# A change to a kernel

A Trainium2 kernel in raw Bass. Each change is traced through the code before it is run; then its result is given, and at the end why.

## The inputs

From the reference program:

~~~python
D_MODEL = 1024
BATCH = 1
SEQ = 256
DEPTH = 2
HEAD_DIM = 64
SCALE = HEAD_DIM ** -0.5
ROPE_THETA = 10000.0
NORM_EPS = 1e-5
BAND = 128
A_HEADS = 8
A_KV_HEADS = 2
A_GROUP = A_HEADS // A_KV_HEADS
CMP_BLOCK = 32
CMP_STRIDE = 16
CMP_HIDDEN = 256
SEL_BLOCK = 64
SEL_TOPK = 16
NSA_WINDOW = 512
NSA_QBLOCK = 64
N_BRANCH = 3
B_HEADS = 8
B_KV_HEADS = 2
B_GROUP = B_HEADS // B_KV_HEADS
B_WINDOW = 128
C_HEADS = 16
C_PATTERNS = ((128, 1), (512, 4), (2048, 16))
A_Q = A_HEADS * HEAD_DIM
A_KV = A_KV_HEADS * HEAD_DIM
A_GATES = A_HEADS * N_BRANCH
B_Q = B_HEADS * HEAD_DIM
B_KV = B_KV_HEADS * HEAD_DIM
EVEN_IN = A_Q + 6 * A_KV + A_GATES + B_Q + 2 * B_KV
EVEN_MIX = A_Q + B_Q
ODD_IN = 3 * C_HEADS * HEAD_DIM
ODD_MIX = C_HEADS * HEAD_DIM
FFN_HIDDEN = -(-8 * D_MODEL // (3 * 256)) * 256
N_EVEN = (DEPTH + 1) // 2
N_ODD = DEPTH // 2
D_HEAD = 64
GRID_W = 64
Q_BLOCK = 128
RMS_EPS = 1e-6
H_A = D_MODEL // (2 * D_HEAD)
WIN_R = 8
WIN_C = 16
H_B = D_MODEL // (2 * D_HEAD)
def setup_inputs(seed=0):
    out = dict(first_inputs(seed))
    for name, value in second_inputs(seed + 1).items():
        if name != "x":
            out[name + "_2"] = value
    return out
def setup_inputs(seed=0):
    import zlib
    import numpy as np
    out = dict(_drawn_inputs(seed))
    spreads = {}
    factors = {'attn_norm': 4.511,
     'final_norm': 2.747,
     'cmp_pe_k': 8.0,
     'cmp_pe_v': 7.512,
     'sinks': 6.771,
     'gq_a_2': 6.423,
     'gk_a_2': 6.609,
     'rpb_a_2': 3.394,
     'gq_b_2': 8.0,
     'gk_b_2': 8.0,
     'g_cq_2': 8.0,
     'g_ckv_2': 5.942,
     'gq_c_2': 8.0,
     'gk_c_2': 8.0,
     'gq_d_2': 13.576,
     'lam_q1_2': 36.768,
     'lam_k1_2': 64.0,
     'lam_q2_2': 2.699,
     'lam_k2_2': 37.957,
     'gk_d_2': 4.001,
     'g_sub_d_2': 8.0}
    for name, (base, spread) in spreads.items():
        noise = np.random.default_rng([zlib.crc32(name.encode()), seed]).standard_normal(out[name].shape)
        drawn = base * np.exp(spread * noise) if base else spread * noise
        out[name] = __import__('jax').numpy.asarray(drawn.astype(out[name].dtype))
    for name, factor in factors.items():
        out[name] = (out[name] * factor).astype(out[name].dtype)
    return out
~~~

## The kernel

This version passes the check below. Parts that the changes do not touch are left out, as marked.

~~~python
import numpy as np
import concourse.bass as bass
from concourse import mybir
from contextlib import ExitStack
F32 = mybir.dt.float32
F32R = mybir.dt.float32r
BF16 = mybir.dt.bfloat16
ALU = mybir.AluOpType
ACT = mybir.ActivationFunctionType
AX = mybir.AxisListType
P = 128
T = 256
NT = T // P
D = 1024
KT = D // P
HD = 64
SCALE = HD ** -0.5
FFN = 2816
FT = FFN // P
NEG = -1.0e30
EPS_1, EPS_2 = 1e-5, 1e-6
MLA_D = 96
LAM_INIT = 0.8 - 0.6 * float(np.exp(-0.3))
CMP = T // 16 - 1
UNIT = 1024
RING = 8
AHEAD = 4
def cut(lo, hi):
    return [(a, min(512, hi - a)) for a in range(lo, hi, 512)]
COLS = {
# ... lines 31 to 41 left out
    def chunk(name, c, tiles, width):
        per = max(k for k in (1, 2, 4, 8) if k * width <= UNIT and tiles % k == 0)
        for k in range(0, tiles, per):
            out.append((name, c, k, per, width))
    def projection(name, which=None):
        tok, feat = COLS[name]
        for c, (_, w) in enumerate(tok + feat):
            if which is None or c in which:
                chunk(name, c, KT, w)
    def ffn(layer):
        for c in range(FT // 2):
            chunk(f"gu{layer}", c, KT, 512)
        for c in range(FT):
            chunk(f"down{layer}", c, 1, D)
# ... lines 56 to 71 left out
UNITS = stream()
FIRST, LAST = {}, {}
# ... lines 74 to 88 left out
NORM_HI = {"norm0": 0, "norm1": 4, "norm2": 8, "norm3": 12, "norm5": 16, "norm6": 20}
STAGES = ("attn0", "attn1", "attn2", "attn3")
INST0 = {"attn0": 0, "attn1": 24, "attn2": 40, "attn3": 56}
PAIR0 = {"attn0": 0, "attn1": 8, "attn2": 16, "attn3": 24}
LAG = 2
TAIL = 4
# ... lines 95 to 99 left out
TABLE_COLS = _c
# ... lines 101 to 106 left out
GAIN_COLS = _c
def net(nc, a, out):
    ctx = ExitStack()
    sems = {}
    def sem(name):
        if name not in sems:
            sems[name] = ctx.enter_context(nc.semaphore(name))
        return sems[name]
    BASE = 16896
    cursor = [BASE]
    def place(name, shape, dtype=F32, at=None):
        size = 2 if dtype == BF16 else 4
        for n in shape[1:]:
            size *= n
        where = cursor[0] if at is None else at
        t = nc.alloc_sbuf_tensor_at(name, shape, dtype, offset=where)
        if at is None:
            cursor[0] = where + (size + 31) // 32 * 32
        return t
# ... lines 126 to 132 left out
    table = place("table", [P, TABLE_COLS])
    gains = place("gains", [P, GAIN_COLS])
# ... lines 135 to 140 left out
    w2 = place("w2", [P, 2, 192])
    pe_sb = place("pe_sb", [P, 2, 16])
    gsub = place("gsub", [P, 1])
# ... lines 144 to 149 left out
    hA = place("hA", [P, NT, D])
# ... lines 151 to 165 left out
    ps = ctx.enter_context(nc.psum_tensor("ps", [P, 8, 512], F32))
    TB, OB, SUM = 4, 6, 3
    OF = (SUM, 0)
    tab = lambda n: table[:, TAB[n][0]:TAB[n][0] + TAB[n][1]]
    ident = tab("ident")
    rt = lambda n, w: tab(n).rearrange("p (t s d) -> p t s d", t=NT, s=2, d=w)
    rope, rope_q, rope_ax = rt("rope", HD), rt("rope_q", HD), rt("rope_ax", HD)
# ... lines 173 to 178 left out
    z0, z1, z2, z3 = zw(2072), zw(3072), zw(2304), zw(1952)
    gT = z[:, 4608:6656].rearrange("p (k t) -> p k t", k=KT)
    heads = lambda ap, w=HD: ap.rearrange("p t (h d) -> p t h d", d=w)
# ... lines 182 to 240 left out
    LANDED = []
    for n in range(len(UNITS)):
        LANDED.append((LANDED[n - RING] if n >= RING else 0) + 16 * len(unit_parts(n)))
    def halves(n):
        _, _, _, ks, w = UNITS[n]
        return tuple(t[:, n % RING, 0:ks * w].rearrange("p (k n) -> p k n", k=ks) for t in (w_hi, w_lo))
    PREP = {
# ... lines 248 to 256 left out
    BLOCK = {s: {key: n for n, key in enumerate(blocks)} for s, blocks in PREP.items()}
    def source(kind, i, t):
        if kind in ("cmp", "ks", "kw", "bk"):
            h = {"cmp": 0, "ks": 4, "kw": 6, "bk": 8}[kind] + i
            return extra[:, t * 1280 + h * P:t * 1280 + (h + 1) * P]
        if kind == "kb":
            return extra[:, 3072 + (t * 2 + i) * P:3072 + (t * 2 + i + 1) * P]
        w, buf, lo = {"qp": (P, z0, 0), "qr": (P, hA, 0), "bq": (P, z0, 1304), "q": (P, z1, 0), "k": (P, z1, 1024),
                      "qa": (P, z2, 0), "ka": (P, z2, 512), "qb": (P, z2, 1536), "qd": (P, z3, 416),
                      "kd": (P, z3, 928), "qc": (MLA_D, lo_q, 0), "kc": (MLA_D, hA, 0)}[kind]
        return buf[:, t, lo + i * w:lo + (i + 1) * w]
    def pair_row(stage, kind, h):
        lo = HD * (h % 2)
        return reg[lo:lo + HD, BLOCK[stage][kind, h // 2], :]
    def dup_row(stage, kind, h, like):
        lo = HD * (like % 2)
        return reg[lo:lo + HD, BLOCK[stage][kind, h], :]
    def mask_passes(m):
        return lambda t: [(ident_b[:, :], mask_b[:, m, P * t:P * t + P * (t + 1)])]
    def count_passes(t):
        return [(ident_r[:, :], logc[:, part, P * t:P * t + P * (t + 1)]) for part in range(2)]
    def bias_passes(h):
        def f(t):
            row = bias_na[:, h, 2 - 2 * t, 63:64]
            return [(ident, bass.AP(row.tensor, row.offset, [row.ap[0], [64, 4], [-1, 64]]))]
        return f
    def instances(stage):
        out = []
        if stage == "attn0":
            for h in range(8):
                for br, (kk, vlo) in enumerate((("ks", 896), ("kw", 1152))):
                    out.append(dict(q=pair_row("prep0", "qr", h), k=dup_row("prep0", kk, h // 4, h),
                                    bias=mask_passes(0), v=(z0, vlo + HD * (h // 4), HD), causal=True, half=h % 2,
                                    pair=h // 2, first=False, last=br == 1, gate=(h, br + 1)))
            for h in range(8):
                out.append(dict(q=pair_row("prep0", "bq", h), k=dup_row("prep0", "bk", h // 4, h),
                                bias=mask_passes(1), v=(z0, 1944 + HD * (h // 4), HD), causal=True, half=h % 2,
                                pair=4 + h // 2, first=True, last=True, sink=h))
        if stage == "attn1":
# ... lines 296 to 318 left out
    INST = {s: instances(s) for s in STAGES}
# ... lines 320 to 323 left out
    def inst_pair(stage, e):
        return PAIR0[stage] + INST[stage][e]["pair"]
    def gated(stage, e):
        return stage == "attn2" or stage == "attn3" and e >= 8
    def prods(stage, p):
        return p - PAIR0["attn2"] + 1 if stage == "attn2" else 8 + p - PAIR0["attn3"] - 3
    def lows(p):
        return p + 1 if p < 24 else p - 3
    def mix_tile(stage, p):
        k = p - PAIR0[stage]
        return k if stage != "attn3" else (k + 4) % 8
    def bank_taken(p):
        if p < 16:
            return mix_lo, lows(p)
        if 24 <= p < 28:
            return mix_hi, p + 1
        return mix_prod, prods("attn2" if p < 24 else "attn3", p)
    def column(kt, t, causal):
        if causal:
            return {(0, 0): 0, (0, 1): P, (1, 1): 2 * P}[kt, t]
        return kt * T + t * P
    def next_units(stage):
        return FIRST[{"attn0": "w_out_e", "attn1": "w_out_o", "attn2": "w_out_e_2", "attn3": "w_out_o_2"}[stage], 0]
    POOL_UNITS = [(next_units("attn0"), next_units("attn0") + RING)]
    POOL_UNITS += [(next_units(st) + AHEAD, next_units(st) + RING) for st in STAGES[1:]]
    NORM_G = [("attn_norm", 0), ("ffn_norm", 0), ("attn_norm", 1), ("ffn_norm", 1), ("final_norm", 0),
              ("norm_e_2", 0), ("norm_o_2", 0)]
    def norm_dst(stage):
        def f(buf, k):
            t, k4 = k // 2, 4 * (k % 2)
            return buf[:, k4:k4 + 4, t * P:(t + 1) * P]
        return f
# ... lines 356 to 372 left out
    def _(pool):
        g = nc.gpsimd
        chain = [0]
        def link(ins):
            chain[0] += 1
            ins.then_inc(sem("pool_chain"), 1)
            pool.wait_ge(sem("pool_chain"), chain[0])
        def power(name, o, i, n):
            pool.wait_ge(sem(name + "_ms"), 1)
            g.tensor_tensor(o, i, halfs[:, 0:n], ALU.pow).then_inc(sem(name + "_rstd"), 1)
        def split(n):
            lo, hi = POOL_UNITS[n]
            pool.wait_ge(lo_ready, lo)
            for u in range(lo, hi):
                pool.wait_ge(hi_ready, u + 1)
                size = UNITS[u][3] * UNITS[u][4]
                g.tensor_tensor(w_lo[:, u % RING, 0:size], w_raw[:, u % RING, 0:size],
                                w_hi[:, u % RING, 0:size].bitcast(F32), ALU.subtract).then_inc(lo_ready, 1)
        def norm_power(k):
            for t in range(NT):
                pool.wait_ge(sem(f"norm{k}_ms"), t + 1)
                g.tensor_tensor(rstd[:, t:t + 1], ms[:, t:t + 1], halfs[:, 0:1], ALU.pow)\
                 .then_inc(sem(f"norm{k}_rstd"), 1)
        link(g.memset(halfs, -0.5))
        norm_power(0)
        g.memset(extra[:, 2560:3072], 0.0).then_inc(sem("zeros"), 1)
        pool.wait_ge(t_filled, FILL["norm0"] + 4)
        g.memset(hA[:, :, 512:1024], 0.0).then_inc(sem("zeros"), 1)
        for t in range(NT):
            pool.wait_ge(acc_free[t], DENSE["w_in_e"] + 2)
            src = z0[:, t, 512:768].rearrange("p (h d) -> p h d", d=HD)
            for c in range(2):
                ins = g.tensor_copy(kd[:, t, 0:4, c, :], src)
        ins.then_inc(sem("cmp_dup"), 1)
        split(0)
        norm_power(1)
        norm_power(2)
        split(1)
        norm_power(3)
        for t in range(NT):
            for k in (4, 5):
                pool.wait_ge(sem(f"norm{k}_ms"), t + 1)
                g.tensor_tensor(rstd[:, t:t + 1], ms[:, t:t + 1], halfs[:, 0:1], ALU.pow)\
                 .then_inc(sem(f"norm{k}_rstd"), 1)
        rp = a["rpb_a_2"]
        n_bias = 0
        for half in range(2):
            for u in range(6):
                dr = u - 2 - half
                src = bass.AP(rp.tensor, rp.offset + (dr + 7) * 31 + 15 - 63, [[1, 64], [15 * 31, 8], [1, 64]])
                pool.dma_start(bias_na[64 * half:64 * half + 64, :, u, :], src).then_inc(sem("bias_in"), 16)
                n_bias += 16
        pool.wait_ge(sem("bias_in"), n_bias)
        def window(h):
            for half in range(2):
                part = bias_na[64 * half:64 * half + 64, h]
                lo = part[:, :, 16:64]
                link(g.affine_select(out=lo, in_=lo, compare_op=ALU.is_ge, fill=NEG, base=8 + 47,
                                     pattern=[[0, 6], [-1, 48]], channel_multiplier=-1))
                hi = part[:, :, 0:48]
                link(g.affine_select(out=hi, in_=hi, compare_op=ALU.is_ge, fill=NEG, base=7 - 63,
                                     pattern=[[0, 6], [1, 48]], channel_multiplier=1))
            pool.sem_inc(sem("bias_ready"), 1)
        power("qa", hrs[:, 0:16], hss[:, 0:16], 16)
        window(0)
# ... lines 438 to 450 left out
        split(3)
        pool.wait_ge(sem("gsub_ready"), 1)
        for t in range(NT):
            pool.wait_ge(acc_free[t], DENSE["gate_o"] + 4)
        gd = gT[:, 4:8, :].rearrange("p (f h) t -> p f (h t)", f=2)
        link(g.tensor_scalar(gd, gd, gsub[:, 0:1], None, ALU.mult))
        for hf in range(2):
            pool.wait_ge(mix_hi, PAIR0["attn3"] + 2 * hf + 2)
            if hf == 0:
                link(g.memset(ones, 1.0))
            link(g.tensor_tensor(od_sq[:, hf, :], odp[:, hf, :], odp[:, hf, :], ALU.mult))
            pool.sem_inc(sem("od_sq"), 1)
        pool.wait_ge(sem("od_ms"), 1)
        g.tensor_tensor(od_rstd, od_rstd, halfs[:, 0:8], ALU.pow).then_inc(sem("od_rstd"), 1)
        g.tensor_tensor(odp, odp, gd, ALU.mult).then_inc(sem("od_gated"), 1)
    @block.scalar
    def _(act):
        n = nc.scalar
        split_to = [0]
        def split(upto):
            for u in range(split_to[0], min(upto, len(UNITS))):
                act.wait_ge(slot_full[u % RING], LANDED[u])
                if u >= RING:
                    act.wait_ge(units_used, u - RING + 1)
                size = UNITS[u][3] * UNITS[u][4]
                n.activation(w_hi[:, u % RING, 0:size], w_raw[:, u % RING, 0:size], ACT.Copy).then_inc(hi_ready, 1)
            split_to[0] = max(split_to[0], min(upto, len(UNITS)))
        def load_gain(k, wait, dst=None):
            name, r = NORM_G[k]
            src = a[name][r:r + 1, :] if name != "final_norm" else a[name].rearrange("(o n) -> o n", o=1)
            if wait is not None:
                act.wait_ge(sem(f"norm{wait}_h"), 4)
            act.dma_start(gb[:, :] if dst is None else dst, src.partition_broadcast(P))\
               .then_inc(sem(f"gain{k}_in"), 16)
        def square(k, t, c, ready, count):
            act.wait_ge(ready, count)
            cols = slice(c * 512, c * 512 + 512)
            n.activation(hA[:, t, cols], x[:, t, cols], ACT.Square, scale=D ** -0.5,
                         accum_out=ss[:, 2 * t + c:2 * t + c + 1]).then_inc(sem(f"norm{k}_ss"), 1)
        def squares_out(name, k):
            for c in range(2):
                for t in range(NT):
                    square(k, t, c, acc_free[t], DENSE[name] + c + 1)
        def squares_down(layer, k):
            for t in range(NT):
                for c in range(2):
                    square(k, t, c, acc_free[t], DENSE[f"down{layer}"] + c + 1)
        def norm_high(stage):
            for k in range(4):
                f = FILL[stage] + k
                act.wait_ge(t_filled, f + 1)
                n.activation(norm_dst(stage)(hT_hi, k), ps[:, TB + f % 2, :].rearrange("p (b t) -> p b t", b=4),
                             ACT.Copy).then_inc(t_hi, 1)
        def drain(stage, fills):
            for k in fills:
                f = FILL[stage] + k
                if f % 2 == 0:
                    act.wait_ge(t_filled, f + 1)
                    rows = MLA_D if stage == "prep3" and k >= 4 else P
                    n.activation(reg[0:rows, 2 * k:2 * k + 2, :].rearrange("p b t -> p (b t)"),
                                 ps[0:rows, TB, :], ACT.Copy).then_inc(t_drained[0], 1)
        def take(name, c, dst, dense=None, done=None):
            d = DENSE[name] + c if dense is None else dense
            act.wait_ge(units_used, done)
            lo, w = dst[1:]
            n.activation(dst[0][:, 0, lo:lo + w], ps[:, 2 * (d % 2), 0:w], ACT.Copy).then_inc(acc_free[0], 1)
        def chunk(name, c, buf):
            done = LAST[name, c]
            split(done + AHEAD)
            take(name, c, (buf, *COLS[name][0][c]), done=done)
        def gate_chunks(name, which, dense):
            for g, c in enumerate(which):
                done = LAST[name, c]
                split(done + AHEAD)
                act.wait_ge(units_used, done)
                for b in range(4):
                    d = dense + 2 * g + b // 2
                    n.activation(gT[:, 4 * g + b, :], ps[:, 2 * (d % 2) + b % 2, 0:T], ACT.Silu)\
                     .then_inc(acc_free[b % 2], 1)
# ... lines 530 to 571 left out
                e = s - LAG - (3 if gated(stage, s - LAG - 3) else 2)
                if 0 <= e < len(inst) and inst[e]["ends"]:
                    mix_high(stage, e)
                if s >= 3 and s % 2:
                    split(base + min(RING, (0 if stage == "attn0" else AHEAD) + (s - 1) // 2))
                if stage == "attn3" and s in (18, 19):
                    hf = s - 18
                    act.wait_ge(sem("od_normed"), hf + 1)
                    n.activation(hT_hi[:, 4 + 2 * hf:6 + 2 * hf, :].rearrange("p h t -> p (h t)"), odp[:, hf, :],
                                 ACT.Copy).then_inc(sem("od_hi"), 1)
        def mix_high(stage, e):
            p = inst_pair(stage, e)
            if stage in ("attn0", "attn1"):
                act.wait_ge(pv_done, INST0[stage] + e + 1)
                src = ps[:, OB + p % 2, 0:T]
            elif stage == "attn3" and p - PAIR0[stage] < 4:
                k = p - PAIR0[stage]
                act.wait_ge(pv_done, INST0[stage] + e + 1)
                n.activation(od[:, k, :], ps[:, OB + p % 2, 0:T], ACT.Copy).then_inc(mix_hi, 1)
                return
            else:
                act.wait_ge(mix_prod, prods(stage, p))
                src = tmp[:, (p % 2) * T:(p % 2) * T + T]
            n.activation(hT_hi[:, mix_tile(stage, p), :], src, ACT.Copy).then_inc(mix_hi, 1)
        act.dma_start(table[:, :], a["tables"]).then_inc(sem("table_in"), 16)
        load_gain(0, None)
        act.dma_start(gains[:, :], a["gains"].partition_broadcast(P)).then_inc(sem("gains_in"), 16)
        for s, name in ((0, "cmp_k_w2"), (1, "cmp_k_w2"), (2, "cmp_v_w2")):
            act.dma_start(w2[:, :, s * 64:s * 64 + 64], a[name][0].rearrange("(f p) n -> p f n", p=P))\
               .then_inc(sem("small_in"), 16)
        act.dma_start(pe_sb[:, 0, :], a["cmp_pe_k"]).then_inc(sem("small_in"), 16)
        act.dma_start(pe_sb[:, 1, :], a["cmp_pe_v"]).then_inc(sem("small_in"), 16)
        act.dma_start(gsub[:, :], a["g_sub_d_2"].rearrange("o n -> n o")).then_inc(sem("small_in"), 16)
        for t in range(NT):
            for c in range(2):
                square(0, t, c, sem(f"x{t}_in"), 16)
        split(4)
        act.wait_ge(sem("table_in"), 16)
        n.activation(ident_b[:, :], ident, ACT.Copy)
        n.activation(ident_r[:, :], ident, ACT.Copy)
        n.activation(mask_b[:, :, :], masks[:, 0:2, :], ACT.Copy)
        n.activation(logc[:, 0, :], masks[:, 2, :], ACT.Copy).then_inc(sem("narrow"), 1)
        norm_high("norm0")
        load_gain(1, 0)
        chunk("w_in_e", 0, z0)
        chunk("w_in_e", 1, z0)
        drain("prep0", range(0, 4))
        chunk("w_in_e", 2, z0)
        drain("prep0", range(4, 7))
        act.wait_ge(acc_free[1], DENSE["w_in_e"] + 3)
        n.activation(small[:, 200:248].rearrange("p (t n) -> p t n", t=2), z0[:, :, 1280:1304], ACT.Exp, scale=-1.0)\
         .then_inc(sem("gate_exp"), 1)
        chunk("w_in_e", 3, z0)
        drain("prep0", range(7, 8))
        chunk("w_in_e", 4, z0)
        done = LAST["cmp_k_w1", 0]
        split(done + AHEAD)
        act.wait_ge(units_used, done)
        n.activation(h1[:, 0:256], ps[0:32, H1, 0:256], ACT.Silu).then_inc(sem("h1"), 1)
        done = LAST["cmp_v_w1", 0]
        split(done + AHEAD)
        act.wait_ge(units_used, done)
        n.activation(h1[:, 256:512], ps[0:32, H1 + 1, 0:256], ACT.Silu).then_inc(sem("h1"), 1)
        drain("prep0", range(8, 11))
        act.wait_ge(sem("cmp_shift"), 1)
        n.activation(cexp, cexp, ACT.Exp).then_inc(sem("cmp_exp"), 1)
        attention("attn0")
        def projection_out(name):
            for c in range(2):
                split(LAST[name, c] + AHEAD)
        projection_out("w_out_e")
        squares_out("w_out_e", 1)
        norm_high("norm1")
        load_gain(2, 1)
        ffn(0)
        squares_down(0, 2)
        norm_high("norm2")
        load_gain(3, 2)
        for c in range(6):
            chunk("w_qkv_o", c, z1)
# ... lines 652 to 655 left out
        squares_out("w_out_o", 3)
        norm_high("norm3")
        load_gain(5, 3)
        load_gain(4, 3, dst=gain_final)
        ffn(1)
        for t in range(NT):
            for c in range(2):
                square(4, t, c, acc_free[t], DENSE["down1"] + c + 1)
            for c in range(2):
                square(5, t, c, sem("norm4_h"), 2 * t + c + 1)
        norm_high("norm5")
        load_gain(6, 5)
        def squares(name, src, count):
            act.wait_ge(sem(name + "_in"), 1)
            n.activation(tmp_heads(src), src, ACT.Square).then_inc(sem(name + "_sq"), 1)
        chunk("w_in_e_2", 0, z2)
        squares("qa", heads(z2[:, :, 0:512]), 8)
        chunk("w_in_e_2", 1, z2)
        squares("ka", heads(z2[:, :, 512:1024]), 8)
        chunk("w_in_e_2", 2, z2)
        drain("prep2", range(0, 2))
        chunk("w_in_e_2", 3, z2)
        squares("qb", heads(z2[:, :, 1536:2048]), 8)
        drain("prep2", range(2, 4))
        chunk("w_in_e_2", 4, z2)
        squares("kb", heads(z2[:, :, 2048:2176]), 2)
        gate_chunks("w_in_e_2", (5, 6), DENSE["gate_e"])
        drain("prep2", range(4, 7))
        attention("attn2")
        projection_out("w_out_e_2")
        squares_out("w_out_e_2", 6)
        norm_high("norm6")
        chunk("w_in_o_2", 0, z3)
        chunk("w_in_o_2", 1, z3)
        squares("qd", heads(z3[:, :, 416:928]), 8)
        for k in range(2):
            f = FILL["lora"] + k
# ... lines 693 to 695 left out
        chunk("w_in_o_2", 2, z3)
        squares("kd", heads(z3[:, :, 928:1440]), 8)
        split(LAST["w_cq_b_2", 0] + AHEAD)
        act.wait_ge(units_used, LAST["w_cq_b_2", 0])
# ... lines 700 to 711 left out
        drain("prep3", range(0, 4))
        for name, src in (("qc", heads(lo_q, MLA_D)), ("kc", kcat)):
            act.wait_ge(sem(name + "_in"), 1)
            n.activation(tmp_heads(src), src, ACT.Square).then_inc(sem(name + "_sq"), 1)
# ... lines 716 to 720 left out
    def _(dve):
# ... lines 722 to 724 left out
        def link(ins):
            chain[0] += 1
            ins.then_inc(sem("dve_chain"), 1)
            dve.wait_ge(sem("dve_chain"), chain[0])
        def signal(ins, name, k=1):
            ins.then_inc(sem(name), 1)
            dve.wait_ge(sem(name), k)
        def split(upto):
            for lo, hi in POOL_UNITS:
                if split_to[0] == lo and upto > lo:
                    split_to[0] = hi
                    if upto > hi:
                        dve.wait_ge(lo_ready, hi)
            for u in range(split_to[0], min(upto, len(UNITS))):
                dve.wait_ge(hi_ready, u + 1)
                size = UNITS[u][3] * UNITS[u][4]
                v.tensor_tensor(w_lo[:, u % RING, 0:size], w_raw[:, u % RING, 0:size],
                                w_hi[:, u % RING, 0:size].bitcast(F32), ALU.subtract).then_inc(lo_ready, 1)
            split_to[0] = max(split_to[0], min(upto, len(UNITS)))
        def stats(k, t, eps, pieces):
            dve.wait_ge(sem(f"norm{k}_ss"), pieces)
            v.scalar_tensor_tensor(out=ms[:, t:t + 1], in0=ss[:, 2 * t:2 * t + 1], scalar=eps,
                                   in1=ss[:, 2 * t + 1:2 * t + 2], op0=ALU.add, op1=ALU.add)\
             .then_inc(sem(f"norm{k}_ms"), 1)
        def scale(k, t, q, dst=None, g=None):
            dve.wait_ge(sem(f"norm{k}_rstd"), t + 1)
            if t == 0 and q == 0:
                dve.wait_ge(sem(f"gain{k}_in"), 16)
            cols = slice(q * 512, q * 512 + 512)
            v.scalar_tensor_tensor(out=(hA if dst is None else dst)[:, t, cols], in0=x[:, t, cols],
                                   scalar=rstd[:, t:t + 1], in1=(gb if g is None else g)[:, cols],
                                   op0=ALU.mult, op1=ALU.mult).then_inc(sem(f"norm{k}_h"), 1)
        def low(stage, k):
            f = FILL[stage] + k
            dve.wait_ge(t_hi, NORM_HI[stage] + k + 1)
            dst = norm_dst(stage)
            v.tensor_tensor(dst(hT_lo, k), ps[:, TB + f % 2, :].rearrange("p (b t) -> p b t", b=4),
                            dst(hT_hi, k).bitcast(F32), ALU.subtract).then_inc(t_drained[f % 2], 1)
        def norm_first(k, eps, pieces):
            stats(k, 0, eps, pieces)
            scale(k, 0, 0)
            scale(k, 0, 1)
        def norm_second(k, eps):
            stage = f"norm{k}"
            stats(k, 1, eps, 4)
            low(stage, 0)
            scale(k, 1, 0)
            low(stage, 1)
            scale(k, 1, 1)
            low(stage, 2)
            low(stage, 3)
        def drain(stage, fills):
            for k in fills:
                f = FILL[stage] + k
                if f % 2:
                    dve.wait_ge(t_filled, f + 1)
                    rows = MLA_D if stage == "prep3" and k >= 4 else P
                    v.tensor_copy(reg[0:rows, 2 * k:2 * k + 2, :].rearrange("p b t -> p (b t)"),
                                  ps[0:rows, TB + 1, :]).then_inc(t_drained[1], 1)
        def wait_taken(name, count):
            for t in range(NT):
                dve.wait_ge(acc_free[t], DENSE[name] + count)
        def take(d, buf, lo, w, done):
            dve.wait_ge(units_used, done)
            v.tensor_copy(buf[:, 1, lo:lo + w], ps[:, 2 * (d % 2) + 1, 0:w]).then_inc(acc_free[1], 1)
        def chunk(name, c, buf):
            done = LAST[name, c]
            split(done + AHEAD)
            take(DENSE[name] + c, buf, *COLS[name][0][c], done)
            wait_taken(name, c + 1)
        def add(name, t, c):
            d = DENSE[name] + c
            cols = slice(c * 512, c * 512 + 512)
            v.tensor_tensor(x[:, t, cols], x[:, t, cols], ps[:, 2 * (d % 2) + t, :], ALU.add)\
             .then_inc(acc_free[t], 1)
        def added(name, t):
            dve.wait_ge(acc_free[t], DENSE[name] + 2)
        def add_down(layer, t):
            name = f"down{layer}"
            if t == 0:
                dve.wait_ge(sem("down_first"), layer + 1)
            else:
                dve.wait_ge(units_used, LAST[name, FT - 1])
            add(name, t, 0)
            add(name, t, 1)
            added(name, t)
        def rotate(src, dst_list, rt_, H, half):
            t_ = tm(H, 2 * half)
            cos, sin = rt_[:, :, 0, :], rt_[:, :, 1, :]
            sh = [P, NT, H, half]
            v.tensor_tensor(t_[:, :, :, 0:half], src[:, :, :, half:2 * half],
                            bc(sin[:, :, 0:half].unsqueeze(2), sh), ALU.mult)
            link(v.tensor_tensor(t_[:, :, :, half:2 * half], src[:, :, :, 0:half],
                                 bc(sin[:, :, half:2 * half].unsqueeze(2), sh), ALU.mult))
            first = dst_list[0]
            link(v.tensor_tensor(first, src, bc(cos.unsqueeze(2), [P, NT, H, 2 * half]), ALU.mult))
            for dst in reversed(dst_list):
                link(v.tensor_tensor(dst, first, t_, ALU.add))
# ... lines 823 to 886 left out
                link(v.tensor_tensor(fac[:, i, :], fac[:, i, :], gates[:, :, h, br], ALU.mult))
            if it.get("lam"):
                link(v.tensor_tensor(fac[:, i, :], fac[:, i, :], bc(lam[:, 2:3], [P, 2]), ALU.mult))
            w = P if it["causal"] else T
            v.tensor_scalar(prob[:, i % 3, 0:w], prob[:, i % 3, 0:w], fac[:, i, 0:1], None, ALU.mult)
            v.tensor_scalar(prob[:, i % 3, 256:512], prob[:, i % 3, 256:512], fac[:, i, 1:2], None, ALU.mult)\
             .then_inc(probs_ready, 1)
        def mix_product(stage, e):
            p = inst_pair(stage, e)
            dve.wait_ge(pv_done, INST0[stage] + e + 1)
            if prods(stage, p) > 2:
                dve.wait_ge(mix_lo, lows(p) - 2)
            v.tensor_tensor(tmp[:, (p % 2) * T:(p % 2) * T + T], ps[:, OB + p % 2, 0:T], gT[:, mix_tile(stage, p), :],
                            ALU.mult).then_inc(mix_prod, 1)
        def mix_low(stage, e):
            p = inst_pair(stage, e)
            if 24 <= p < 28:
                return
            src = tmp[:, (p % 2) * T:(p % 2) * T + T] if gated(stage, e) else ps[:, OB + p % 2, 0:T]
            dve.wait_ge(mix_hi, p + 1)
            k = mix_tile(stage, p)
            v.tensor_tensor(hT_lo[:, k, :], src, hT_hi[:, k, :].bitcast(F32), ALU.subtract).then_inc(mix_lo, 1)
        norm_first(0, EPS_1, 2)
        norm_second(0, EPS_1)
        split(4)
        dve.wait_ge(sem("narrow"), 1)
        link(v.tensor_tensor(logc[:, 1, :], masks[:, 2, :], logc[:, 0, :].bitcast(F32), ALU.subtract))
        chunk("w_in_e", 0, z0)
        rotate(heads(z0[:, :, 0:512]), [heads(hA[:, :, 0:512])], rope_q, 8, 32)
        dve.sem_inc(sem("q0_ready"), 1)
        chunk("w_in_e", 1, z0)
        rotate(heads(z0[:, :, 768:896]), [kd[:, :, 4:6, 0, :], kd[:, :, 4:6, 1, :]], rope, 2, 32)
        dve.sem_inc(sem("ks_ready"), 1)
        drain("prep0", range(0, 4))
        chunk("w_in_e", 2, z0)
        rotate(heads(z0[:, :, 1024:1152]), [kd[:, :, 6:8, 0, :], kd[:, :, 6:8, 1, :]], rope, 2, 32)
        dve.sem_inc(sem("kw_ready"), 1)
        drain("prep0", range(4, 7))
        dve.wait_ge(t_drained[0], (FILL["prep0"] + 6 + 1) // 2)
        dve.wait_ge(t_drained[1], (FILL["prep0"] + 6) // 2)
        dve.wait_ge(sem("small_in"), 96)
        bt32 = tmp[:, 0:1024].rearrange("p (s l n) -> p s l n", s=2, l=16)
        link(v.memset(tmp[:, 0:1024], 0.0))
        for s in range(2):
            for u in range(2):
                for l2 in range(2):
                    pr = slice(64 * l2, 64 * l2 + 64)
                    blk = reg[pr, BLOCK["prep0"]["cmp", 2 * s + u], :]
                    src = bass.AP(blk.tensor, blk.offset + l2, [blk.ap[0], [2, 16], [16, CMP]])
                    ins = v.tensor_tensor(bt32[pr, s, :, u * CMP:(u + 1) * CMP], src,
                                          bc(pe_sb[pr, s, :].unsqueeze(2), [64, 16, CMP]), ALU.add)
        link(ins)
        link(v.tensor_copy(bt_hi[:, :, :, :], bt32))
        signal(v.tensor_tensor(bt_lo[:, :, :, :], bt32, bt_hi[:, :, :, :].bitcast(F32), ALU.subtract), "blocks")
        chunk("w_in_e", 3, z0)
        rotate(heads(z0[:, :, 1304:1816]), [heads(z0[:, :, 1304:1816])], rope_q, 8, 32)
        rotate(heads(z0[:, :, 1816:1944]), [kd[:, :, 8:10, 0, :], kd[:, :, 8:10, 1, :]], rope, 2, 32)
        dve.sem_inc(sem("b_ready"), 1)
        drain("prep0", range(7, 8))
        chunk("w_in_e", 4, z0)
        link(v.tensor_scalar(nsink, sinks, -1.0, None, ALU.mult))
        dve.wait_ge(sem("gate_exp"), 1)
        link(v.tensor_scalar(small[:, 200:248], small[:, 200:248], 1.0, None, ALU.add))
        link(v.reciprocal(small[:, 200:248], small[:, 200:248]))
        split(LAST["cmp_v_w1", 0])
        drain("prep0", range(8, 11))
        dve.wait_ge(sem("h1_T"), 1)
        dve.wait_ge(sem("zeros"), 2)
        for f in range(2):
            ins = v.tensor_copy(h1k[:, f, :], ps[:, HT, 32 * f:32 * f + 2 * CMP])
        ins.then_inc(sem("h1k"), 1)
        for f in range(2):
            for u in range(2):
                lo = 64 + 32 * f + CMP * u
                ins = v.tensor_copy(h1v[:, f, u, :, 0:CMP], bc(ps[:, HT, lo:lo + CMP].unsqueeze(1), [P, 4, CMP]))
        ins.then_inc(sem("h1v"), 1)
        dve.wait_ge(sem("kc"), 1)
        v.tensor_scalar(kcT, ps[:, KC, 0:2 * CMP], SCALE, None, ALU.mult).then_inc(sem("kc_sb"), 1)
        dve.wait_ge(sem("vc"), 1)
        for u in range(2):
            for h in range(4):
                ins = v.tensor_copy(vbd[32 * h:32 * h + 32, u, 64 * h:64 * h + 64],
                                    ps[32 * h:32 * h + 32, VC, 64 * u:64 * u + 64])
        ins.then_inc(sem("vc_sb"), 1)
        dve.wait_ge(sem("cmp_scores"), 1)
# ... lines 972 to 1018 left out
        for c in range(6):
            chunk("w_qkv_o", c, z1)
            if c < 4:
                sec = heads(z1[:, :, 512 * c:512 * c + 512])
                rotate(sec, [sec], rope_q if c < 2 else rope, 8, 32)
                dve.sem_inc(sem("qk1_ready"), 1)
            if 1 <= c < 5:
                drain("prep1", range(2 * c - 2, 2 * c))
# ... lines 1027 to 1039 left out
        def head_stats(name, at, H, w, src):
            dve.sem_inc(sem(name + "_in"), 1)
            dve.wait_ge(sem(name + "_sq"), 1)
            sq = tmp_heads(src)
            link(v.tensor_reduce(out=hss[:, at:at + NT * H].rearrange("p (t h) -> p t h", t=NT), in_=sq, axis=AX.X,
                                 op=ALU.add))
            signal(v.tensor_scalar(hss[:, at:at + NT * H], hss[:, at:at + NT * H], 1.0 / w, EPS_2, ALU.mult, ALU.add),
                   name + "_ms")
        def head_scale(name, at, H, w, src, g=None):
            dve.wait_ge(sem(name + "_rstd"), 1)
            r_ = hrs[:, at:at + NT * H].rearrange("p (t h) -> p t h", t=NT)
            link(v.tensor_tensor(src, src, bc(r_.unsqueeze(3), [P, NT, H, w]), ALU.mult))
            if g is not None:
                for t in range(NT):
                    ins = v.tensor_tensor(src[:, t], src[:, t], bc(g.unsqueeze(1), [P, H, w]), ALU.mult)
                link(ins)
# ... lines 1056 to 1068 left out
        def rotate_axial(src, dst, c, s, H):
            cos, sin = gtab[:, :, c, :], gtab[:, :, s, :]
            t_ = tm(H).rearrange("p t h (b c) -> p t h b c", b=4)
            s_ = src.rearrange("p t h (b c) -> p t h b c", b=4)
            for b in range(4):
                ins = v.tensor_tensor(t_[:, :, :, b, :], s_[:, :, :, b ^ 1, :],
                                      bc(sin[:, :, 16 * b:16 * b + 16].unsqueeze(2), [P, NT, H, 16]), ALU.mult)
            link(ins)
            link(v.tensor_tensor(src, src, bc(cos.unsqueeze(2), [P, NT, H, HD]), ALU.mult))
            for d_ in dst:
                link(v.tensor_tensor(d_, src, tm(H), ALU.add))
        qa, ka = heads(z2[:, :, 0:512]), heads(z2[:, :, 512:1024])
        qb, kb = heads(z2[:, :, 1536:2048]), heads(z2[:, :, 2048:2176])
        chunk("w_in_e_2", 0, z2)
        head_stats("qa", 0, 8, HD, qa)
# ... lines 1084 to 1086 left out
        head_scale("qa", 0, 8, HD, qa, gain("gq_a_2"))
        dve.sem_inc(sem("qa_ready"), 1)
        chunk("w_in_e_2", 1, z2)
        head_stats("ka", 16, 8, HD, ka)
        split(LAST["w_in_e_2", 2] + AHEAD)
        head_scale("ka", 16, 8, HD, ka, gain("gk_a_2"))
        dve.sem_inc(sem("ka_ready"), 1)
        chunk("w_in_e_2", 2, z2)
        drain("prep2", range(0, 2))
# ... lines 1096 to 1209 left out
    def _(pe):
        m = nc.tensor
        def open_fill(f):
            if f >= 2:
                pe.wait_ge(t_drained[f % 2], f // 2)
        def drained(f):
            pe.wait_ge(t_drained[0], (f + 2) // 2)
            pe.wait_ge(t_drained[1], (f + 1) // 2)
        def transpose_blocks(stage, fills):
            for k in fills:
                f = FILL[stage] + k
                open_fill(f)
                for b, (kind, i) in enumerate(PREP[stage][2 * k:2 * k + 2]):
                    for t in range(NT):
                        src = source(kind, i, t)
                        ins = m.transpose(ps[0:src.shape[1], TB + f % 2, b * T + t * P:b * T + t * P + P], src, ident)
                ins.then_inc(t_filled, 1)
        def from_norm(k, stage):
            for t in range(NT):
                for q in range(2):
                    pe.wait_ge(sem(f"norm{k}_h"), 2 * t + q + 1)
                    f = FILL[stage] + 2 * t + q
                    open_fill(f)
                    for b in range(4):
                        kt = 4 * q + b
                        ins = m.transpose(ps[:, TB + f % 2, b * P:b * P + P], hA[:, t, kt * P:(kt + 1) * P], ident)
                    ins.then_inc(t_filled, 1)
            drained(FILL[stage] + 2)
            late[0] = FILL[stage] + 3
        late = [None]
        def tile_ready(kk):
            if kk >= 4 and late[0] is not None:
                drained(late[0])
                late[0] = None
        def product(o, lhs, rhs, start, stop):
            m.matmul(o, lhs[1], rhs[0], start=start, stop=False)
            m.matmul(o, lhs[0], rhs[0], start=False, stop=False)
            return m.matmul(o, lhs[0], rhs[1], start=False, stop=stop)
        def chunk(name, c, dense, lhs=(hT_hi, hT_lo), tiles=KT):
            for u in range(FIRST[name, c], LAST[name, c]):
                pe.wait_ge(lo_ready, u + 1)
                _, _, k0, ks, w = UNITS[u]
                tile_ready(k0 + ks - 1)
                wh, wl = halves(u)
                for t in range(NT):
                    if k0 == 0 and dense >= 2:
                        pe.wait_ge(acc_free[t], dense - 1)
                    for k in range(ks):
                        kk = k0 + k
                        l = tuple(b[:, kk, t * P:(t + 1) * P] for b in lhs)
                        ins = product(ps[:, 2 * (dense % 2) + t, 0:w], l, (wh[:, k, :], wl[:, k, :]),
                                      kk == 0, kk == tiles - 1)
                ins.then_inc(units_used, 1)
# ... lines 1263 to 1314 left out
            def down(j, t):
                u = FIRST[f"down{layer}", j]
                pe.wait_ge(lo_ready, u + 1)
                wh, wl = halves(u)
                for half in range(2):
                    cols = slice(half * 512, half * 512 + 512)
                    l = tuple(b[:, j, t * P:(t + 1) * P] for b in (hid_hi, hid_lo))
                    ins = product(ps[:, 2 * ((d + half) % 2) + t, :], l, (wh[:, 0, cols], wl[:, 0, cols]),
                                  j == 0, j == FT - 1)
                return ins
# ... lines 1325 to 1334 left out
        def attention(stage, at_step=None):
            inst, i0, f0 = INST[stage], INST0[stage], FILL[stage]
            for s in range(len(inst) + LAG + 1):
# ... lines 1338 to 1352 left out
                if 0 <= j < len(inst):
# ... lines 1354 to 1356 left out
                    for kt in range(NT):
                        for t in range(NT):
                            if not (causal and kt > t):
                                col = column(kt, t, causal)
                                ins = m.transpose(ps[:, TB + f % 2, col:col + P],
                                                  prob[:, i % 3, 256 * t + kt * P:256 * t + kt * P + P], ident)
                    ins.then_inc(t_filled, 1)
                j = s - LAG - 1
                if 0 <= j < len(inst):
                    i, f, it = i0 + j, f0 + j, inst[j]
                    p = inst_pair(stage, j)
                    buf, lo, w = it["v"]
                    rows = slice(64 * it["half"], 64 * it["half"] + w)
                    if it["opens"] and p >= 2:
                        pe.wait_ge(*bank_taken(p - 2))
                    if it["opens"] and stage == "attn0" and it["pair"] < 4:
                        q = it["pair"]
                        m.matmul(ps[:, OB + p % 2, 0:T], vbd[:, q // 2, P * (q % 2):P * (q % 2) + P],
                                 pcT[:, q // 2, :], start=True, stop=False, skip_group_check=True)
                    pe.wait_ge(t_drained[f % 2], f // 2 + 1)
                    o = ps[rows, OB + p % 2, 0:T]
                    m.matmul(o, buf[:, 0, lo:lo + w], probT[:, i % 2, 0:T], start=it["first"], stop=False,
                             skip_group_check=True)
                    if it["causal"]:
                        ins = m.matmul(ps[rows, OB + p % 2, P:T], buf[:, 1, lo:lo + w], probT[:, i % 2, T:T + P],
                                       start=False, stop=it["last"], skip_group_check=True)
                    else:
                        ins = m.matmul(o, buf[:, 1, lo:lo + w], probT[:, i % 2, T:2 * T], start=False,
                                       stop=it["last"], skip_group_check=True)
                    ins.then_inc(pv_done, 1)
                if at_step:
                    at_step(s)
        pe.wait_ge(sem("table_in"), 16)
        from_norm(0, "norm0")
        d = DENSE["w_in_e"]
        chunk("w_in_e", 0, d)
        chunk("w_in_e", 1, d + 1)
        pe.wait_ge(sem("q0_ready"), 1)
        transpose_blocks("prep0", range(0, 4))
        chunk("w_in_e", 2, d + 2)
        pe.wait_ge(sem("cmp_dup"), 1)
        pe.wait_ge(sem("ks_ready"), 1)
        transpose_blocks("prep0", range(4, 7))
        chunk("w_in_e", 3, d + 3)
        pe.wait_ge(sem("kw_ready"), 1)
        transpose_blocks("prep0", range(7, 8))
        chunk("w_in_e", 4, d + 4)
        pe.wait_ge(sem("blocks"), 1)
        for t in range(NT):
            pe.wait_ge(acc_free[t], d + 5)
        for s, name in enumerate(("cmp_k_w1", "cmp_v_w1")):
            for u in range(FIRST[name, 0], LAST[name, 0]):
                pe.wait_ge(lo_ready, u + 1)
                wh, wl = halves(u)
                for k in range(4):
                    l = UNITS[u][2] + k
                    ins = product(ps[0:32, H1 + s, 0:256], (bt_hi[:, s, l, :], bt_lo[:, s, l, :]),
# ... lines 1414 to 1418 left out
        for s in range(2):
            for f in range(2):
                lo = 32 * (2 * s + f)
                ins = m.transpose(ps[:, HT, lo:lo + 32], h1[:, 256 * s + P * f:256 * s + P * f + P], ident[0:32, 0:32])
        ins.then_inc(sem("h1_T"), 1)
        pe.wait_ge(sem("h1k"), 1)
        pe.wait_ge(sem("small_in"), 96)
        for f in range(2):
            ins = m.matmul(ps[:, KC, 0:2 * CMP], w2[:, f, 0:128], h1k[:, f, :], start=f == 0, stop=f == 1)
        ins.then_inc(sem("kc"), 1)
        pe.wait_ge(sem("h1v"), 1)
        for u in range(2):
            for f in range(2):
                ins = m.matmul(ps[:, VC, 64 * u:64 * u + 64], h1v[:, f, u, :, :].rearrange("p h c -> p (h c)"),
                               w2[:, f, 128:192], start=f == 0, stop=f == 1)
        ins.then_inc(sem("vc"), 1)
        drained(FILL["prep0"] + 10)
# ... lines 1436 to 1448 left out
        for u in range(2):
            for t in range(NT):
                ins = m.transpose(ps[:, TB + f % 2, (2 * u + t) * P:(2 * u + t + 1) * P],
                                  pcmp[:, u, t, :, :].rearrange("p h c -> p (h c)"), ident)
        ins.then_inc(t_filled, 1)
        drained(f)
# ... lines 1455 to 1517 left out
        for k in range(2):
            f = FILL["lora"] + k
            open_fill(f)
            for b in range(2):
                for t in range(NT):
                    c = min(2 * k + b, 2)
                    ins = m.transpose(ps[:, TB + f % 2, b * T + t * P:b * T + t * P + P],
                                      z3[:, t, c * P:(c + 1) * P], ident)
            ins.then_inc(t_filled, 1)
        chunk("w_in_o_2", 2, d + 2)
# ... lines 1528 to 1561 left out
def rotation(angles, signs, scale=1.0):
    t = np.stack([np.cos(angles), np.sin(angles) * signs], axis=1).astype(np.float32) * np.float32(scale)
    return t.reshape(NT, P, -1).transpose(1, 0, 2).reshape(P, -1)
def tables():
    f = np.float32
    pos = np.arange(T, dtype=f)
    def turned(p, dim, theta):
        inv = (1.0 / (f(theta) ** (np.arange(0, dim, 2, dtype=f) / f(dim)))).astype(f)
        a = (p[:, None] * inv[None, :]).astype(f)
        return np.concatenate([a, a], 1), np.concatenate([-np.ones(dim // 2, f), np.ones(dim // 2, f)])
# ... lines 1572 to 1592 left out
def kernel(**inputs):
# ... lines 1594 to 1602 left out
    aps = {name: nc.dram_tensor("in_" + name, v.shape, F32, kind="ExternalInput").ap() for name, v in arrays.items()}
    out = nc.dram_tensor("out_0", (1, T, D), F32, kind="ExternalOutput").ap()
# ... lines 1605 to 1608 left out
~~~

## The check

Each version is built for the chip and then run in the instruction-level simulator with its race detector on. The run must end, and the outputs must be finite and agree with the reference within bounds. A version can fail by a data race, a semaphore race, a deadlock, NaN or inf, wrong values, a read of memory that it has not written, or a refusal by the build. The simulator fills memory that was never written with NaN and refuses most reads of bytes that still belong to an earlier tile. The race detector takes semaphore waits and drains, with what follows from them, as order. Queue order serves between TensorE's matmuls and transposes, except in the row-tile case below; on another engine it does not order a compute instruction's write after an earlier compute instruction's read, whatever the distance. It also counts as data races, when nothing orders them, two engines on one PSUM bank and 32-partition quadrant, reads included; two matmuls from different row tiles of one tiling mode into one bank and quadrant; and two Pool instructions in which different Q7 cores both read or both write the same 16 partitions, the cores being counted from each operand's start partition. A wait on an engine's compute instruction covers its earlier compute instructions. Most reads of SBUF or PSUM bytes last written under another tensor's name are refused, padding included.

## Change 1, to the kernel above

~~~diff
--- before.py
+++ after.py
@@ -395,6 +395,13 @@
                  .then_inc(sem(f"norm{k}_rstd"), 1)
         link(g.memset(halfs, -0.5))
         norm_power(0)
+        for s, name in ((0, "cmp_k_w2"), (1, "cmp_k_w2"), (2, "cmp_v_w2")):
+            pool.dma_start(w2[:, :, s * 64:s * 64 + 64], a[name][0].rearrange("(f p) n -> p f n", p=P))\
+                .then_inc(sem("small_in"), 16)
+        pool.dma_start(pe_sb[:, 0, :], a["cmp_pe_k"]).then_inc(sem("small_in"), 16)
+        pool.dma_start(pe_sb[:, 1, :], a["cmp_pe_v"]).then_inc(sem("small_in"), 16)
+        pool.dma_start(gsub[:, :], a["g_sub_d_2"].rearrange("o n -> n o")).then_inc(sem("small_in"), 16)
+        pool.dma_start(gains[:, :], a["gains"].partition_broadcast(P)).then_inc(sem("gains_in"), 16)
         g.memset(extra[:, 2560:3072], 0.0).then_inc(sem("zeros"), 1)
         pool.wait_ge(t_filled, FILL["norm0"] + 4)
         g.memset(hA[:, :, 512:1024], 0.0).then_inc(sem("zeros"), 1)
@@ -593,27 +600,21 @@
                 act.wait_ge(mix_prod, prods(stage, p))
                 src = tmp[:, (p % 2) * T:(p % 2) * T + T]
             n.activation(hT_hi[:, mix_tile(stage, p), :], src, ACT.Copy).then_inc(mix_hi, 1)
-        act.dma_start(table[:, :], a["tables"]).then_inc(sem("table_in"), 16)
         load_gain(0, None)
-        act.dma_start(gains[:, :], a["gains"].partition_broadcast(P)).then_inc(sem("gains_in"), 16)
-        for s, name in ((0, "cmp_k_w2"), (1, "cmp_k_w2"), (2, "cmp_v_w2")):
-            act.dma_start(w2[:, :, s * 64:s * 64 + 64], a[name][0].rearrange("(f p) n -> p f n", p=P))\
-               .then_inc(sem("small_in"), 16)
-        act.dma_start(pe_sb[:, 0, :], a["cmp_pe_k"]).then_inc(sem("small_in"), 16)
-        act.dma_start(pe_sb[:, 1, :], a["cmp_pe_v"]).then_inc(sem("small_in"), 16)
-        act.dma_start(gsub[:, :], a["g_sub_d_2"].rearrange("o n -> n o")).then_inc(sem("small_in"), 16)
+        act.dma_start(ident, a["tables"][:, 0:P]).then_inc(sem("ident_in"), 16)
+        act.dma_start(table[:, P:], a["tables"][:, P:]).then_inc(sem("table_in"), 16)
         for t in range(NT):
             for c in range(2):
                 square(0, t, c, sem(f"x{t}_in"), 16)
-        split(4)
+        split(1)
+        norm_high("norm0")
+        load_gain(1, 0)
+        chunk("w_in_e", 0, z0)
         act.wait_ge(sem("table_in"), 16)
         n.activation(ident_b[:, :], ident, ACT.Copy)
         n.activation(ident_r[:, :], ident, ACT.Copy)
         n.activation(mask_b[:, :, :], masks[:, 0:2, :], ACT.Copy)
         n.activation(logc[:, 0, :], masks[:, 2, :], ACT.Copy).then_inc(sem("narrow"), 1)
-        norm_high("norm0")
-        load_gain(1, 0)
-        chunk("w_in_e", 0, z0)
         chunk("w_in_e", 1, z0)
         drain("prep0", range(0, 4))
         chunk("w_in_e", 2, z0)
@@ -908,12 +909,12 @@
             v.tensor_tensor(hT_lo[:, k, :], src, hT_hi[:, k, :].bitcast(F32), ALU.subtract).then_inc(mix_lo, 1)
         norm_first(0, EPS_1, 2)
         norm_second(0, EPS_1)
-        split(4)
+        chunk("w_in_e", 0, z0)
+        dve.wait_ge(sem("table_in"), 16)
+        rotate(heads(z0[:, :, 0:512]), [heads(hA[:, :, 0:512])], rope_q, 8, 32)
+        dve.sem_inc(sem("q0_ready"), 1)
         dve.wait_ge(sem("narrow"), 1)
         link(v.tensor_tensor(logc[:, 1, :], masks[:, 2, :], logc[:, 0, :].bitcast(F32), ALU.subtract))
-        chunk("w_in_e", 0, z0)
-        rotate(heads(z0[:, :, 0:512]), [heads(hA[:, :, 0:512])], rope_q, 8, 32)
-        dve.sem_inc(sem("q0_ready"), 1)
         chunk("w_in_e", 1, z0)
         rotate(heads(z0[:, :, 768:896]), [kd[:, :, 4:6, 0, :], kd[:, :, 4:6, 1, :]], rope, 2, 32)
         dve.sem_inc(sem("ks_ready"), 1)
@@ -944,6 +945,7 @@
         dve.sem_inc(sem("b_ready"), 1)
         drain("prep0", range(7, 8))
         chunk("w_in_e", 4, z0)
+        dve.wait_ge(sem("gains_in"), 16)
         link(v.tensor_scalar(nsink, sinks, -1.0, None, ALU.mult))
         dve.wait_ge(sem("gate_exp"), 1)
         link(v.tensor_scalar(small[:, 200:248], small[:, 200:248], 1.0, None, ALU.add))
@@ -1386,7 +1388,7 @@
                     ins.then_inc(pv_done, 1)
                 if at_step:
                     at_step(s)
-        pe.wait_ge(sem("table_in"), 16)
+        pe.wait_ge(sem("ident_in"), 16)
         from_norm(0, "norm0")
         d = DENSE["w_in_e"]
         chunk("w_in_e", 0, d)
~~~

### Trace

**Step 1. The hunks.**
- Pool: after `norm_power(0)`, seven DMAs are added. Six go into `w2`, `pe_sb` and `gsub`, adding 16 each to `small_in`. One goes into `gains`, adding 16 to `gains_in`.
- ACT: those seven DMAs and the whole-table DMA are removed. `ident` (128 columns, `ident_in`) and `table[:, P:]` (`table_in`) replace the latter. `split(4)` becomes `split(1)`. `norm_high("norm0")`, `load_gain(1, 0)` and `chunk("w_in_e", 0, z0)` move ahead of the `table_in` wait and the four narrowing copies.
- DVE: `split(4)` goes. Chunk 0, a new `table_in` wait, the rotation and `q0_ready` now precede the `narrow` wait and the `logc` subtraction.
- DVE: a `gains_in` wait is added before `nsink`.
- PE: the opening wait is on `ident_in` instead of `table_in`.

**Step 2. Pool DMAs: legality and counts.** Are the operands legal from this queue? They are plain FP32 DRAM-to-SBUF copies with no cast. The Trainium skill's DMA page allows plain DMAs from GpSimd; only the DMA transpose is tied to SP or ACT. `gsub` takes 128 four-byte elements through a rearranged access pattern, which is slow but not a crossbar transpose. `w2[:, :, s*64:s*64+64]` keeps partitions in dim 0 and has 64 contiguous floats last.

The `small_in` total is 3 + 1 + 1 + 1 = 6 DMAs, or 96. DVE waits `sem("small_in"), 96` before reading `pe_sb`; PE waits 96 before `w2`. Each wait is for the full sum, so partial completions of several DMAs cannot satisfy it. The destinations are disjoint: `w2` columns 0:64, 64:128, 128:192, `pe_sb` halves 0 and 1, `gsub` and `gains`.

Could they wait on something circular? They follow `norm_power(0)`, which waits `norm0_ms` 1 and 2. Those come from DVE `stats`, which needs only ACT squares of x and, through `scale(0,0,·)` in between, `norm0_rstd` 1 and `gain0_in`. Pool's first pow supplies the former. The second `stats` runs before any `low`, so nothing there needs `small_in`. The cycle question closes.

**Step 3. Readers of `gains` and `gsub`.** `gains` now lands later. The printed early consumer is `v.tensor_scalar(nsink, sinks, ...)`, preceded by the new `dve.wait_ge(sem("gains_in"), 16)`. The definition of `sinks` is left out; whether it lies in `gains` or `table`, both waits have been passed by DVE at that point. The later `gain("gq_a_2")` reads are on DVE after that wait. Pool's `gsub` read follows `gsub_ready`, whose producer is left out; a DVE producer would follow `small_in` 96. Other consumers in attention and `scale_probs` are partly left out and are not guessed at.

**Step 4. The split table.** `act.dma_start(ident, a["tables"][:, 0:P])` needs `TAB["ident"]` to start at column 0 with width 128. The complement `table[:, P:]` then covers the rest without overlap. The `TAB` order is in left-out lines; the slices plainly presume it, and a different order would give wrong table contents. Nothing printed contradicts column 0. The source and destination widths of the second DMA are both TABLE_COLS − 128.

**Step 5. PE with `ident` only.** PE waits `ident_in` 16, then `from_norm` transposes with `ident`. Does PE touch other table columns before they land? Early masks and counts go through `mask_b`, `ident_b`, `ident_r` and `logc`, all of them copies. No other table read is printed in the `w_in_e` stretch.

**Step 6. ACT reads `ident` without waiting `ident_in`.** `n.activation(ident_b[:, :], ident, ACT.Copy)` follows only `table_in`, a different DMA on the same queue. The skill's DMA page says queue order does not order completion, so `table_in` proves nothing about `ident`. Another path is needed. ACT has already run `norm_high("norm0")`, which waits `t_filled` FILL+1 to FILL+4. PE raises those on transposes issued after `pe.wait_ge(sem("ident_in"), 16)`. So the chain is DMA, `ident_in`, PE, `t_filled`, ACT. The moved `norm_high` itself supplies this edge, and the race question is answered.

**Step 7. Splits by hand.** With chunk 0 of width 512, `per` = 2 and there are 4 units, taken here as units 0 to 3; `LAST` is 4.
- ACT: `split(1)` does unit 0. `norm_high` follows, then `chunk` calls `split(8)` for units 1 to 7. All are below RING, so there is no `units_used` wait. `take` waits `units_used` 4.
- DVE: after `norm_second`, `chunk` calls `split(8)`, waiting `hi_ready` 1 to 8 and raising `lo_ready` 1 to 8. PE chunk 0 needs 1 to 4, and chunk 1 needs 5 to 8.
- Chunk 1: ACT `split(12)` waits `units_used` 1 to 4, already reached.

Does `norm_high` ahead of the splits block anything? Fill 0 needs `norm0_h` 1. ACT raises `t_hi` 1, DVE `low(0)` drains, and fill 2 opens at `t_drained[0]` 1. None of these needs a weight unit. PE's final `drained(FILL+2)` and later `late` wait are met by `low(2)` and `low(3)`, which DVE issues before its chunk split. `hi_ready` and `lo_ready` still rise from one engine each here; the Pool ranges start at `w_out_e`.

**Step 8. DVE reordering.** `rotate` reads `rope_q` in the table, after `dve.wait_ge(sem("table_in"), 16)`. Its input z0 is covered by `wait_taken("w_in_e", 1)`, both halves. It writes `hA[:, :, 0:512]`. PE's norm transposes read those bytes earlier; DVE passed `units_used` 4, raised by PE matmuls issued after the transposes. Pool's `memset` touches columns 512:1024 only, after `t_filled` FILL+4. ACT's squares in `hA` precede the scales through `norm0_ss`. Inside `rotate`, the links order the multiplication results and the two-part `t_`.

**Step 9. Later narrowing.** DVE waits `narrow` after `q0_ready`; ACT raises it after its chunk 0 and `table_in`, before its chunk 1. No cycle arises. `logc[:, 1]` reads `logc[:, 0]` after `narrow`. Does PE still see these copies ordered before attention? `q0_ready` no longer implies `narrow`, but `ks_ready` comes from DVE after that wait, and PE waits it before `prep0` fills 4 to 6. The increment is on the fourth ACT copy, and a wait on it covers the earlier three.

**Step 10. `load_gain(1, 0)`.** It still waits `norm0_h` 4 before overwriting `gb`, so all four DVE reads are finished. PSUM use is unchanged: `norm_high` and `low` alternate through `t_filled`, `t_hi` and `t_drained`, and chunk 0 uses banks 0 and 1 (or the other accumulator pair), apart from TB.

**Step 11. Weighing.** No printed access loses its order. The riskiest is ACT's read of `ident` under the wrong-looking semaphore, closed by `act.wait_ge(t_filled, f + 1)` behind PE's `ident_in` wait. Residual doubt lies in the hidden position of `ident` in the table (wrong values if not first) and in hidden early readers of `gains` (a race). The forecast is a pass.

Verdict before the run: it passes the check (chance of passing: 87 in 100).

### Result

The version passed the check.

## Why change 1 passed

A near version failed with a data race:

~~~text
RaceCondition: Single-core race (core 0)
READ(gains_56) without proper synchronization with prior op WRITE(gains_56) that updates gains_in to 16, but this READ only waited on gains_in >= 0. The prior op is SDMA packets on SWDGE queue 0 (qPoolDynamic) engines 0,1,2,3,4,5,6,7,8,9,10,11,12,13,14,15 (#6 on engine 0).
Prior Instruction I-725 :  PL DMACopy out=[dt.float32@gains_56_set:[[1224, 128], [1, 1224]]] in=[dt.float32@in_gains_set:[[0, 128], [1, 1224]]] queue=qPoolDynamic mode=Copy oob_is_err=True cce_op=AluOpType.bypass single_packet=False ant_dge_precooked=False  update:S[gains_in]+=16
[cut]
~~~

From that version to this one:

~~~diff
--- before.py
+++ after.py
@@ -946,4 +946,5 @@
         drain("prep0", range(7, 8))
         chunk("w_in_e", 4, z0)
+        dve.wait_ge(sem("gains_in"), 16)
         link(v.tensor_scalar(nsink, sinks, -1.0, None, ALU.mult))
         dve.wait_ge(sem("gate_exp"), 1)
~~~

The move that could most easily have broken is the `gains` load. The diff shifts it from the ACT queue to Pool and puts it after all six `small_in` DMAs, so no earlier wait speaks for it. DVE then reads it, likely first in `link(v.tensor_scalar(nsink, sinks, -1.0, None, ALU.mult))`; the definition of `sinks` is left out. The line that holds is `dve.wait_ge(sem("gains_in"), 16)` directly before.

The near version lacks only that line. Its message names the write, DMA I-725 on qPoolDynamic updating `gains_in` by 16, and a read that "only waited on gains_in >= 0". The reader is cut off, so `nsink` is likely.

No `gains_in` wait is printed in the starting kernel. There the `gains` DMA was issued on ACT before the six small loads, and DVE waits `sem("small_in"), 96` earlier than `nsink`. The Trainium skill's DMA page says a completion increment lands only after earlier writes from the same SDMA engine, so that wait likely covered `gains`. With `gains` last, and on Pool, it cannot.

The deciding rule, from the message and the DMA page: with no drain between, a DMA's data is ordered by waiting for its own full completion count, unless later increments on the same queue and the same engines cover it.

The trace in hindsight. The forecast was right. Step 3 decided it: it paired the later `gains` landing with the new `gains_in` wait before `nsink`, the line whose absence raced. One sentence is too strong: step 6 says `table_in` proves nothing about `ident`. By the same-engine rule quoted above, the later load also spans 128 partitions and so uses the same 16 engines, and its full count likely covers `ident` as well; the step's conclusion stands. Recounted: 6 small DMAs give 96; chunk 0 has 4 units of 2 tiles if its width is 512; `split(8)` and `split(12)` follow.

Step 11 ranked the `ident` read as riskiest; its chain through `t_filled` holds.

Step 3 (`sinks`, the `gsub_ready` producer), step 4 (position of `ident` in the table) and step 7 (width) rested on left-out lines. The pass settles in the simulator the doubts about the `ident` columns and hidden early `gains` readers; on a chip, not run.

To carry over. When a load moves to another DMA queue or behind other loads, check each reader for a wait on that load's own semaphore, since a wait on a different load may have covered it only through the old issue order.
